# A change to a kernel

A Trainium2 kernel in Tile. Each change is traced through the code before it is run; then its result is given, and at the end why.

## The inputs

From the reference program:

~~~python
D_MODEL = 1024
BATCH = 1
SEQ = 2048
DEPTH = 2
GRID_W = 64
CTX_LEN = 256
EPS = 1e-6
POOL_GROUPS = 4
POOL_WINDOWS = (2, 4, 8, 16)
POOL_WIDTH = D_MODEL // 4
POOL_GROUP_DIM = POOL_WIDTH // POOL_GROUPS
HEAD_DIM = 128
N_Q_HEADS = (D_MODEL - POOL_WIDTH) // HEAD_DIM
N_KV_HEADS = 2
ATT_WIDTH = N_Q_HEADS * HEAD_DIM
KV_WIDTH = N_KV_HEADS * HEAD_DIM
Q_BLOCK = 128
ROPE_THETA = 10000.0
ROPE_FREQS = HEAD_DIM // 4
EVEN_SPLITS = (POOL_WIDTH, 2 * POOL_WIDTH, 2 * POOL_WIDTH + ATT_WIDTH,
               2 * POOL_WIDTH + ATT_WIDTH + KV_WIDTH, 2 * POOL_WIDTH + ATT_WIDTH + 2 * KV_WIDTH)
EVEN_IN = 2 * POOL_WIDTH + 2 * ATT_WIDTH + 2 * KV_WIDTH
EVEN_MIX = POOL_WIDTH + ATT_WIDTH
HY_ORDER = 2
HY_WIDTH = 3 * D_MODEL // 4
HY_EMB = 33
HY_BANDS = (HY_EMB - 1) // 2
HY_HIDDEN = 64
HY_DECAY_TARGET = 1e-2
HY_FAST_DECAY = 0.3
HY_SLOW_DECAY = 1.5
FN_WIDTH = D_MODEL - HY_WIDTH
ODD_IN = (HY_ORDER + 2) * HY_WIDTH + 2 * FN_WIDTH
ODD_MIX = HY_WIDTH + FN_WIDTH
~~~

The reference program's inputs, by name, type and shape:

~~~text
x: float32 [1, 2048, 1024]
c: float32 [1, 1024]
ctx: float32 [1, 256, 1024]
c_ctx: float32 [1024]
w_mod: float32 [2, 1024, 3072]
b_mod: float32 [2, 3072]
norm_g: float32 [2, 1024]
ev_w_in: float32 [1, 1024, 2560]
ev_w_out: float32 [1, 1024, 1024]
pool_w: float32 [1, 4, 64, 64]
pool_scale: float32 [1, 256]
q_norm_g: float32 [1, 128]
k_norm_g: float32 [1, 128]
od_w_in: float32 [1, 1024, 3584]
od_w_out: float32 [1, 1024, 1024]
hy_conv_w: float32 [1, 3, 2304]
hy_conv_b: float32 [1, 2304]
hy_w1: float32 [1, 33, 64]
hy_b1: float32 [1, 64]
hy_w2: float32 [1, 64, 64]
hy_b2: float32 [1, 64]
hy_w3: float32 [1, 64, 3072]
hy_freq: float32 [1, 64]
hy_skip: float32 [1, 2, 768]
fn_w: float32 [1, 256, 256]
final_g: float32 [1024]
~~~

## The kernel

This version passes the check below. Parts that the changes do not touch are left out, as marked.

~~~python
import heapq
import math
from contextlib import ExitStack
import numpy as np
import concourse.bass as bass
import concourse.tile as tile
from concourse import mybir
from concourse._compat import with_exitstack
from concourse.masks import make_identity
F32 = mybir.dt.float32
F32R = mybir.dt.float32r
AF = mybir.ActivationFunctionType
# ... lines 13 to 16 left out
P = 128
D = 1024
KD = D // P
L = 2048
CTX = 256
NB = L // 512
EPS = 1e-6
HD = 128
# ... lines 25 to 28 left out
SCALE = HD ** -0.5
EV_IN = 2560
OD_IN = 3584
HW_ = 768
NCH = HW_ // P
# ... lines 34 to 39 stand in the diff
    "S2 S1 S4 T0 D S3 p S0 M T1 V3 E1 F E0 V4 E3 E4 N T2 T3 E2 Z T4",
    "T0 S0 S1 S3 T1 S2 T2 S4 M V0 E0 V1 E1 E3 F T3 V2 E2 E4 Z T4",
]
PK1 = {"c": 0, "c_ctx": 8, "b0": 16, "b1": 40, "g0": 64, "g1": 72, "ps": 80}
PK2 = {"cw": 0, "cb": 54, "skip": 72, "fr": 84}
PK = (PK1, PK2, PK1)
# ... lines 46 to 48 left out
def constants():
# ... lines 50 to 62 left out
    n2 = np.arange(N2, dtype=f64)
# ... lines 64 to 88 left out
    edge = np.ones((2, P, 16))
    for gi, win in enumerate(WINDOWS):
# ... lines 91 to 98 left out
    for gi, win in enumerate(WINDOWS):
# ... lines 100 to 106 left out
def fft16(v, X, T, inv, s=None):
    C = X.shape[3]
    R, I = (16, 0) if inv else (0, 16)
# ... lines 110 to 112 left out
    def at(A, start, *dims):
        a = A if isinstance(A, bass.AP) else A[:]
        return bass.AP(a.tensor, a.offset + start * C, [a.ap[0]] + [[x * C, n] for x, n in dims] + [[1, C]])
    ops = []
    def put(dst, fn):
        ops.append((fn, 0.07 + 1.05e-3 * math.prod(dst.shape[1:])))
# ... lines 119 to 132 left out
    add, sub = ALU.add, ALU.subtract
# ... lines 134 to 194 left out
def tile_net(ctx, tc, i, k, out, keep=None):
    nc = tc.nc
    v, s, g, pe, sy = nc.vector, nc.scalar, nc.gpsimd, nc.tensor, nc.sync
    keep = {} if keep is None else keep
    def pool(stack, name, bufs=1, space=None, **kw):
        if space is not None:
            kw["space"] = space
        return stack.enter_context(tc.tile_pool(name=name, bufs=bufs, **kw))
    def mv(dst, src, eng=None):
        (eng or sy).dma_start(dst.bitcast(F32) if dst.dtype == F32R else dst, src.bitcast(F32) if src.dtype == F32R else src)
    dr = pool(ctx, "dr", 1, DRAM)
    def dram(name, shape, dt=F32):
        t = dr.tile(list(shape), dt, name=name)
        keep[name] = t
        return t
    qT = [[dram(f"qT{h}{x}", (P, L)) for x in "hl"] for h in range(NH)]
    kTd = [[dram(f"kT{h}{x}", (P, NKEY)) for x in "hl"] for h in range(NKV)]
    vd = [dram(f"v{x}", (NKEY, NKV * HD)) for x in "hl"]
    sg0 = [dram(f"sg0_{m}", (P, L)) for m in range(8)]
    av = [dram(f"av{m}", (P, L)) for m in range(2)]
    y0d = dram("y0", (KD, P, L))
    x1d = dram("x1", (L, D))
    h1T = [[dram(f"h1T{b}_{m}", (P, 2, 512)) for m in range(KD)] for b in range(NB)]
    ud = [dram(f"u{m}", (P, L)) for m in range(18)]
    sg1 = [dram(f"sg1_{m}", (P, L)) for m in range(8)]
    fid = [dram(f"fi{m}", (P, L)) for m in range(2)]
    y1d = [dram(f"y1{x}", (len(kks), P, L)) for x, kks in (("e", EARLY), ("l", LATE))]
    def y1_part(kk):
        n, kks = (0, EARLY) if kk in EARLY else (1, LATE)
        return y1d[n][kks.index(kk)]
# ... lines 225 to 230 stand in the diff
    cp = pool(ctx, "cp")
    ident = cp.tile([P, P], F32, name="ident")
    make_identity(nc, ident)
    ones = cp.tile([P, P], F32, name="ones")
    g.memset(ones, 1.0)
    col1 = cp.tile([P, P], F32, name="col1")
    col2 = cp.tile([P, P], F32, name="col2")
# ... lines 238 to 241 left out
    def split_to(src, hi, lo, hi_eng, lo_eng):
        if hi_eng is s:
            s.copy(hi, src)
        else:
            hi_eng.tensor_copy(hi, src)
        lo_eng.tensor_sub(lo, src, hi.bitcast(F32))
    def mm3(acc, ah, al, bh, bl, first, last):
        pe.matmul(acc, ah, bh, start=first, stop=False)
        pe.matmul(acc, ah, bl, start=False, stop=False)
        pe.matmul(acc, al, bh, start=False, stop=last)
    class Event:
        t = None
    class Lane:
        def __init__(self):
            self.todo, self.free, self.ready, self.wait = [], 0.0, 0.0, None
        def add(self, gen):
            self.todo.append(gen)
        def took(self, now, us):
            self.free = max(self.free, now) + us
        def upto(self, now, t):
            any_ = False
            while self.todo:
# ... lines 264 to 271 left out
                if got is None:
                    self.todo.pop(0)
                elif isinstance(got, Event):
                    self.wait = got
                else:
                    self.took(now, got[0])
                    self.ready = self.free + got[1]
            return any_
    class Jobs:
# ... lines 281 to 283 left out
        def lane(self):
            self.lanes.append(Lane())
            return self.lanes[-1]
        def at(self, t, us, fn):
            heapq.heappush(self.later, (t, self.n, us, fn))
            self.n += 1
        def store(self, dst, src):
            self.late.append((dst, src))
# ... lines 292 to 294 left out
        def pump(self):
            more = True
            while more:
                more = False
                if self.later and self.later[0][0] <= self.now:
# ... lines 300 to 302 left out
                    more = True
# ... lines 304 to 309 left out
        def until(self, done):
            self.pump()
            while not done():
                times = [self.later[0][0]] if self.later else []
                for ln in self.lanes:
                    if ln.todo and (ln.wait is None or ln.wait.t is not None):
                        w = ln.ready if ln.wait is None else max(ln.ready, ln.wait.t)
                        times.append(max(ln.free, w) - self.ahead)
                self.flush()
                self.now = max(self.now, min(times))
                self.pump()
# ... lines 321 to 323 left out
    def load_wout(sp, wp, w, kks, dst, gb, wait=4.0, eng=sy, ve=v):
# ... lines 325 to 329 left out
        for x, kk in enumerate(kks):
# ... lines 331 to 333 left out
            raw = raws.pop(x)
            ve.tensor_mul(raw, raw, gb)
            wh = wp.tile([P, D], F32R, tag=f"woh{kk}", name=f"woh{kk}")
            wl = wp.tile([P, D], F32R, tag=f"wol{kk}", name=f"wol{kk}")
            s.copy(wh, raw)
            yield 1.2, 3.0
            ve.tensor_sub(wl, raw, wh.bitcast(F32))
            dst[kk] = wh, wl
            yield 1.2, 0.0
    def load_gate(wp, n):
        gb = wp.tile([P, D], F32, tag="gate", name=f"gate{n}", bufs=1)
        sy.dma_start(gb, gated[n].rearrange("(o a) b -> o (a b)", o=1).to_broadcast([P, D]))
        return gb
    def rstd_steps(sp, ss, n, tag, scale):
        var = sp.tile([P, n], F32, tag=tag + "va", name=tag + "va")
        v.tensor_scalar(out=var, in0=ss, scalar1=scale, scalar2=EPS, op0=ALU.mult, op1=ALU.add)
# ... lines 350 to 356 left out
        v.tensor_scalar(out=sd, in0=sd, scalar1=-0.5, scalar2=1.5, op0=ALU.mult, op1=ALU.add)
        v.tensor_mul(r, r, sd)
        yield r
    def normed_steps(sp, xs):
        nt = len(xs)
        ss = sp.tile([P, nt], F32, tag="ss", name="ss")
        for t in range(nt):
            jk = sp.tile([P, D], F32, tag="jk", name="jk", bufs=1)
            s.activation(jk, xs[t], AF.Square, accum_out=ss[:, t : t + 1])
        yield 0.0, 1.0 * nt
        for r in rstd_steps(sp, ss, nt, "n", 1.0 / D):
            if type(r) is tuple:
                yield r
        for t in range(nt):
            v.tensor_scalar(out=xs[t], in0=xs[t], scalar1=r[:, t : t + 1], scalar2=None, op0=ALU.mult)
        yield 0.7 * nt + 0.6, 0.5
    def modulated_steps(sp, pp, xs, gs, sh, emit, lo_eng):
        nt = len(xs)
        w = nt * P
        for m in range(KD):
            pt = pp.tile([P, 512], F32, tag="tp", name="tp")
            for t in range(nt):
                pe.transpose(pt[:, t * P : (t + 1) * P], xs[t][:, m * P : (m + 1) * P], ident)
            hf = sp.tile([P, 512], F32, tag="hf", name="hf")
            s.activation(hf[:, :w], pt[:, :w], AF.Identity, bias=sh[:, m : m + 1], scale=gs[:, m : m + 1])
# ... lines 382 to 394 stand in the diff
        eng.dma_start(raw, bass.AP(w.tensor, w.offset + kk * P * OD_IN + m0 * P, [[OD_IN, P], [(m1 - m0) * P, 2], [1, P]]))
    with ExitStack() as st, tc.manual_schedule(engines=EVERY):
        sp = pool(st, "a_sb", 2)
        wp = pool(st, "a_w", 16)
        pm = pool(st, "a_ps", 4, PSUM)
# ... lines 400 to 404 left out
        def load_tb(tb):
            if tb % 2 == 0:
                xt = sp.tile([P, 4, D], F32, tag="xt", name="xt", bufs=1)
# ... lines 408 to 418 left out
        def weights(c0, dst):
            raws = []
            for kk in range(KD + 4):
                if kk < KD:
                    raw = wp.tile([P, 256], F32, tag="raw", name="raw", bufs=6)
                    sy.dma_start(raw, i["ev_w_in"][0, kk * P : (kk + 1) * P, c0 : c0 + 256])
                    raws.append(raw)
                if kk > 3:
                    wh = wp.tile([P, 256], F32R, tag="wh", name="wh")
                    wl = wp.tile([P, 256], F32R, tag="wl", name="wl")
                    split_to(raws.pop(0), wh, wl, s, g)
                    dst.append((wh, wl))
                    yield 0.8, 0.0
        def norm_parts(xs):
            ss = sp.tile([P, 4], F32, tag="ss", name="ss")
            for t in range(4):
                jk = sp.tile([P, D], F32, tag="jk", name="jk", bufs=1)
                s.activation(jk, xs[t], AF.Square, accum_out=ss[:, t : t + 1])
                yield
            for r in rstd_steps(sp, ss, 4, "n", 1.0 / D):
                yield
            for t in range(4):
                v.tensor_scalar(out=xs[t], in0=xs[t], scalar1=r[:, t : t + 1], scalar2=None, op0=ALU.mult)
                if t == 1:
                    yield
        with ExitStack() as s2:
# ... lines 445 to 461 left out
            w1 = hc_.tile([66, P], F32, name="hw1")
            w2 = hc_.tile([P, P], F32, name="hw2")
# ... lines 464 to 472 left out
            for n, name in enumerate(("hy_freq", "hy_b1", "hy_b2")):
                src = i[name]
# ... lines 475 to 511 left out
                acc = pm.tile([P, 512], F32, tag="acc", name="macc")
# ... lines 513 to 540 left out
            def hidden(src, w):
                accs = []
                for b in range(2):
                    accs.append(pm.tile([P, 512], F32, tag="acc", name="facc"))
# ... lines 545 to 589 left out
            for half in range(2):
                h4 = hd2[half * 64 : half * 64 + 64].rearrange("p (a b) -> p a b", a=8)
                up, dn = slice(4 * half, 4 * half + 4), slice(4 - 4 * half, 8 - 4 * half)
# ... lines 593 to 600 left out
        hp = pool(st, "a_h", 18)
        class Aside:
            def __init__(self):
                self.todo, self.free, self.ready = [], 0.0, 0.0
            def add(self, gen):
                self.todo.append(gen)
# ... lines 607 to 616 left out
            def until(self, gen=None):
                while self.todo if gen is None else gen in self.todo:
                    self.step()
        now = [0.0]
# ... lines 621 to 625 left out
        def turn(xs, gs, sh, tiles, lo_eng=(v, v)):
# ... lines 627 to 690 left out
        def modulation():
# ... lines 692 to 698 left out
            def sums(blk):
                ac = acs.pop(blk)
                for e in range(2):
                    at = 2 * blk + e
                    pe.matmul(mc[:, at : at + 1], ac[:, e * P : (e + 1) * P], ones[:, 0:1], start=True, stop=True)
# ... lines 704 to 736 left out
        def mixer():
            invw = sp.tile([P, 2], F32, name="invw", bufs=1)
            sy.dma_start(invw, k["invw"])
            for m in range(2):
# ... lines 741 to 746 left out
                src = av[m].rearrange("p (a b) -> p a b", a=N2)
# ... lines 748 to 752 left out
                for c in range(2):
# ... lines 754 to 766 left out
                    w0, w1 = WINDOWS[2 * m], WINDOWS[2 * m + 1]
                    lo_s, hi_s = 8 - w1 // 2, 24 + w1 // 2
                    wid, cur = 1, u
                    while wid < w1:
                        hi_s -= wid
                        pr = slice(0, P) if wid < w0 else slice(64, P)
                        mid = (lo_s + hi_s) // 2
# ... lines 774 to 789 left out
                        acc = pm.tile([P, 512], F32, tag="acc", name="pacc")
                        pe.matmul(acc, bd, u[:, 8 + 8 * b : 16 + 8 * b, :].rearrange("p a b -> p (a b)"), start=True, stop=True)
                        y = sp.tile([P, 512], F32, tag="ev", name="py", bufs=3)
                        v.scalar_tensor_tensor(out=y.rearrange("p (a b) -> p a b", a=8), in0=acc.rearrange("p (a b) -> p a b", a=8), scalar=col1[:, PK1["ps"] + m : PK1["ps"] + m + 1],
                                               in1=sg[:, 8 * b : 8 * b + 8, c0 : c0 + 64],
                                               op0=ALU.mult, op1=ALU.mult)
# ... lines 796 to 799 left out
            acc = pm.tile([P, 512], F32, tag="acc", name="acc")
# ... lines 801 to 804 left out
        def cols(hT, w, m):
            acc = pm.tile([P, 512], F32, tag="acc", name="acc")
            cl = slice(m * P, (m + 1) * P)
# ... lines 808 to 810 left out
        def heads_part(hT, w, nt, tb, nm, dst, col0, accs=None):
# ... lines 812 to 816 left out
            for t in range(nt):
                acc = accs[t] if accs else rows(hT, w, t)
                s.copy(raw[:, t].rearrange("p h d -> p (h d)"), acc[:, :256])
                for h in range(2):
                    jk = sp.tile([P, HD], F32, tag="qjk", name="qjk", bufs=1)
# ... lines 822 to 827 left out
        def v_part(hT, w, nt, key0, accs=None):
# ... lines 829 to 838 left out
        def c_part(hT, w, mts, tb):
            for m, (kind, n) in enumerate(mts):
                acc = cols(hT, w, m)
                ev = sp.tile([P, 512], F32, tag="ev", name="ev", bufs=3)
# ... lines 843 to 871 left out
        accs = [pm.tile([P, 512], F32, tag="acc", name="acc") for _ in range(4)]
# ... lines 873 to 957 left out
        sp = pool(st, "f_u", 1, side="right")
# ... lines 959 to 1054 left out
        acc = pm.tile([P, 512], F32, tag="acc", name="oacc")
# ... lines 1056 to 1058 left out
    with ExitStack() as st:
        ptp = pool(st, "b_pt", 6)
        vp = pool(st, "b_v", 1)
        sp = pool(st, "b_sb", 2)
# ... lines 1063 to 1069 left out
        def load_k(kv):
# ... lines 1071 to 1073 left out
            for c in range(5):
                cl = slice(c * 512, c * 512 + span(c))
# ... lines 1076 to 1106 left out
        def scores(B, c):
# ... lines 1108 to 1112 left out
            cl = slice(c * 512, c * 512 + n)
# ... lines 1114 to 1163 left out
        def store():
            while stores:
                mv(*stores.pop())
# ... lines 1167 to 1238 left out
        with tc.manual_schedule(engines=EVERY):
# ... lines 1240 to 1252 left out
            before = None
            for n in range(len(blocks)):
# ... lines 1255 to 1258 left out
                for what in BLOCK[odd + 2 * len(ready)].split():
# ... lines 1260 to 1262 left out
                    elif x == "p":
                        next(prep, None)
                    elif x == "T":
                        turned(cur, c)
                    elif x == "V" and (odd and c < 3 or before):
                        values(key if odd and c < 3 else before, c)
                    elif x == "D" and before:
                        diagonals(before)
                    elif x == "N" and before:
                        finish(before)
                    elif nxt and x in "SMEZ":
                        if x == "S":
                            scores(nxt, c)
                        elif x == "M":
                            highest(nxt)
                        elif x == "E":
# ... lines 1279 to 1283 left out
                if odd:
                    before = key
                else:
                    if n == len(blocks) // 2:
                        load_v(1)
                    store()
                    prefetch(n + 4)
            values(before, 3)
            values(before, 4)
            diagonals(before)
            finish(before)
            store()
            while queue:
                fill()
    def squares(sp, pj, xs, tag="tp"):
        nt = len(xs)
        s2 = sp.tile([P, nt, 2], F32, tag="s2", name="s2")
        for t in range(nt):
            for x in range(2):
                jk = pj.tile([P, 512], F32, tag=tag, name="jk")
                s.activation(jk, xs[t][:, x * 512 : (x + 1) * 512], AF.Square, accum_out=s2[:, t, x : x + 1])
        yield 0.0, 1.3 * nt
        ss = sp.tile([P, nt], F32, tag="ss", name="ss")
        v.tensor_reduce(out=ss, in_=s2, axis=AX.X, op=ALU.add)
        for r in rstd_steps(sp, ss, nt, "n", 1.0 / D):
            if type(r) is tuple:
# ... lines 1310 to 1324 stand in the diff
    hts1 = {}
    def load_h(x):
        if x < len(STEPS):
            _, tb, kk = STEPS[x]
            y = x // GS * GS * 2 - 1 - x
            if x >= GS and x % GS <= HL:
# ... lines 1331 to 1336 left out
    def load_w(x):
        if x < len(STEPS) and x % GS < KD:
            gi, _, kk = STEPS[x]
            w = wts[gi, kk] = d_w.tile([P, 2, 4, P], F32R, tag="w", name="dw")
            mv(w.rearrange("p x a b -> p (x a b)"), wid[gi][kk].rearrange("p x a -> p (x a)"))
    with ExitStack() as st, tc.manual_schedule(engines=EVERY):
        sp = pool(st, "c_sb", 2)
        hp = pool(st, "c_h", 8)
        wp = pool(st, "c_w", 1)
        ep = pool(st, "c_e", 3)
# ... lines 1347 to 1351 left out
        jobs = Jobs()
        dve, ctl = jobs.lane(), jobs.lane()
        def load_xs(tb, x):
            x2 = sp.tile([P, 2, D], F32, tag="xt", name="cxt", bufs=4)
# ... lines 1356 to 1358 left out
        def split_y(t):
            if t < 16:
                src = ys.pop(t)
                y = yps[1].tile([P, 2, KD, P], F32R, tag="y", name="y2")
                s.copy(y[:, 0], src)
                v.tensor_sub(y[:, 1], src, y[:, 0].bitcast(F32))
                dve.took(jobs.now, 1.1)
# ... lines 1366 to 1371 left out
        def first_weights():
            for n, mt in enumerate(FIRST):
                for x in range(2):
                    kl = slice(4 * x, 4 * x + 4)
                    raw = ep.tile([P, 4, P], F32, tag="ev", name="craw")
                    sy.dma_start(raw, i["od_w_in"][0, x * 512 : (x + 1) * 512, mt * P : (mt + 1) * P].rearrange("(k p) c -> p k c", p=P))
# ... lines 1378 to 1380 left out
                if n == 0:
                    xs[1] = [load_xs(1, x) for x in range(2)]
        hts, free, turned_ = {}, {-1: Event()}, {}
        free[-1].t = 0.0
        def turn_one(tb, m):
# ... lines 1386 to 1394 stand in the diff
            jobs.store(h1T[tb][m], h)
            if m < KD - 1:
                jobs.at(jobs.now + 1.6, 0.43, lambda: turn_one(tb, m + 1))
            else:
                turned_[tb].t = jobs.now + 1.5
                if tb + 2 < NB:
                    xs[tb + 2] = [load_xs(tb + 2, x) for x in range(2)]
        def norm(tb):
# ... lines 1403 to 1406 left out
            for t in range(4):
                v.tensor_scalar(out=slabs[t], in0=slabs[t], scalar1=r[:, t : t + 1], scalar2=None, op0=ALU.mult)
# ... lines 1409 to 1411 left out
        def project0(tb):
            accs = [pp.tile([P, 512], F32, tag=f"acc{n}", name=f"cacc{n}") for n in range(4)]
            for ns in ((0, 1, 2, 3),) if tb < NB - 1 else ((0,), (1,), (2,), (3,)):
                for kk in range(KD):
                    jobs.until(lambda: turned_[tb].t is not None or len(hts[tb]) > kk + C_EARLY)
                    hi, lo = hts[tb][kk]
                    for n in ns:
                        mm3(accs[n], ws[n][0][:, kk, :], ws[n][1][:, kk, :], hi, lo, kk == 0, kk == KD - 1)
                    if kk < KD - 1:
                        jobs.pe(0.65 * len(ns))
# ... lines 1422 to 1434 stand in the diff
            u = per.tile([P, N2, P], F32, tag="u", name="u0")
            z = per.tile([P, N2, P], F32, tag="ct", name="z0")
            X = per.tile([P, 2, N2, P], F32, tag="B", name="X0")
            u0.append(u)
            Xs[0] = X
            w0, w1, w2, wb = (col2[:, x : x + 1] for x in (0, 18, 36, PK2["cb"]))
            for tb in range(2):
                yield columns[tb]
                sy.dma_start(u[:, 4 * tb : 4 * tb + 4, :], ud[0][:, tb * 512 : (tb + 1) * 512].rearrange("p (a b) -> p a b", a=4))
            yield 0.0, FIRST_Z
            def turn(slots):
# ... lines 1446 to 1448 left out
                zT = sp.tile([P, 4, P], F32, tag="zT", name="czT")
                s.copy(zT[:, : len(slots)], pt[:, : len(slots)])
                jobs.at(jobs.now + 1.3, 0.44 * len(slots), lambda: mm(slots, zT))
            def mm(slots, zT):
                for x in range(0, len(slots), 2):
                    acc = pm.tile([P, 2, 2, P], F32, tag="acc", name="ca")
                    for q in range(2):
                        for r in range(2):
                            pe.matmul(acc[:, r, q, :], dft[:, slots[x + q], r, :], zT[:, x + q, :], start=True, stop=True)
                    to = slice(slots[x], slots[x] + 2) if slots[x] < 15 else slice(15, None, -15)
                    s.copy(X[:, :, to, :], acc)
            def add(dst, src, w):
                v.scalar_tensor_tensor(out=dst, in0=src, scalar=w, in1=dst, op0=ALU.mult, op1=ALU.add)
            for tb, a, b, sets in ((1, 1, 7, ((1, 2, 3, 4), (5, 6))), (2, 7, 11, ((7, 8, 9, 10),)),
                                   (3, 11, 16, ((11, 12, 13, 14), (15, 0)))):
                yield columns[tb]
                s.activation(z[:, a:b], u[:, a:b], AF.Identity, bias=wb, scale=w1)
                if tb == 3:
                    s.activation(z[:, 0], u[:, 0], AF.Identity, bias=wb, scale=w1)
                yield 0.0, 0.5 + 0.12 * (b - a)
                add(z[:, a:b], u[:, a - 1 : b - 1], w0)
                if tb < 3:
                    add(z[:, a:b], u[:, a + 1 : b + 1], w2)
                else:
                    add(z[:, a : b - 1], u[:, a + 1 : b], w2)
                    add(z[:, 15, : P - 1], u[:, 0, 1:], w2)
                    add(z[:, 0, 1:], u[:, 15, : P - 1], w0)
                    add(z[:, 0], u[:, 1], w2)
# ... lines 1477 to 1486 left out
        tiles = {}
# ... lines 1488 to 1502 left out
        for tb in range(NB):
# ... lines 1504 to 1518 left out
            if tb == NB - 1:
                woside.close()
                per = pool(tables, "e_c", 1, side="right")
# ... lines 1522 to 1526 left out
                jobs.lane().add(next_weights())
            if tb:
                project0(tb - 1)
        for x in range(HL):
            load_h(x)
        project0(NB - 1)
        jobs.finish()
        for mt in FIRST:
            udone[mt].t = 0.0
    QK, QU = (g, sy, s)[QSEL % 3], (g, sy, s)[QSEL // 3]
    with ExitStack() as st, tc.manual_schedule(engines=EVERY):
        bp = pool(st, "e_b", 2)
        sp = pool(st, "e_sb", 2)
        ct = pool(st, "e_ct", 3)
        it = pool(st, "e_it", 1)
        idft = it.tile([P, N2, 2, P], F32, name="idft")
        took = [1]
        def third():
            took[0] += 1
            return (bp if (took[0] - 1) % 3 else per).tile([P, 2, N2, P], F32, tag="B", name=f"gB{took[0]}")
        p1 = pool(st, "e_p1", 2, PSUM)
        jobs = Jobs(AHEAD, SLOW)
        dve, ctl = jobs.lane(), jobs.lane()
# ... lines 1550 to 1562 left out
        cdone = {mt: Event() for mt in convs}
# ... lines 1564 to 1568 left out
                room[6 * (o + 1) + j] = gdone[n - 3] if before_[1] else s1done[units.index((before_[0], 1))]
                if o == 0:
                    room[j] = gdone[n - 3] if before_[1] else s1done[n - 2]
        cout, lastz, final = {}, [], Event()
        def conv(n):
# ... lines 1574 to 1602 stand in the diff
            g.dma_start(idft, k["idft"])
            yield 0.0, 0.0
        def s1(n):
            if n > 1:
                yield s4done[n - 2]
            yield zready[n]
            X = Xs[n] = third()
            z = zs.pop(n)
            zT = {}
            def turn(b):
                pt = p1.tile([P, 4, P], F32, tag="to", name="gt_")
                for q in range(4):
                    pe.transpose(pt[:, q, :], z[:, 4 * b + q, :], ident)
                zT[b] = sp.tile([P, 4, P], F32, tag="zT", name="zT")
                s.copy(zT[b], pt)
                jobs.at(jobs.now + 1.3, 1.75, lambda: mm(b))
            def mm(b):
# ... lines 1620 to 1622 left out
                for h in range(2):
                    acc = p1.tile([P, 2, 2, P], F32, tag="a", name="ga")
                    for q in range(2):
                        for r in range(2):
                            pe.matmul(acc[:, r, q, :], dft[:, 4 * b + 2 * h + q, r, :], zT[b][:, 2 * h + q, :], start=True, stop=True)
                    s.copy(X[:, :, 4 * b + 2 * h : 4 * b + 2 * h + 2, :], acc)
# ... lines 1629 to 1631 left out
        def s4(n):
            j, o = units[n]
            idx = o * NCH + j
            mt = 6 * (o + 1) + j
            yield cdone[mt]
            T, z = Ts.pop(n), cout.pop(mt)
            if o:
# ... lines 1639 to 1641 left out
                sg = per.tile([P, N2, P], F32, tag="ct", name="gsg")
                QK.dma_start(sg, sg1[j].rearrange("p (a b) -> p a b", a=N2))
                yield 0.0, 5.0
            def part(b):
                acc = p1.tile([P, 4, P], F32, tag="to", name="go")
# ... lines 1647 to 1649 left out
                jobs.at(jobs.now + (LAG if b else LAG0), 0.0, lambda: gated(b, acc))
# ... lines 1651 to 1678 left out
        def take_z(n):
            mt = units[n][0]
            yield cdone[mt]
            zs[n] = cout.pop(mt)
            zready[n].t = jobs.now
        def conv_units():
            for n, (j, o) in enumerate(units):
                yield s1done[n]
                X = Xs.pop(n)
                T = Ts[n] = third()
                Ks = {}
                def load_K(b):
                    Ks[b] = sp.tile([P, 2, 4, P], F32, tag="K", name="gK", bufs=4)
# ... lines 1692 to 1697 left out
                for b in range(4):
                    sl = slice(4 * b, 4 * b + 4)
# ... lines 1700 to 1712 left out
        s1lane, s4lane = jobs.lane(), jobs.lane()
# ... lines 1714 to 1719 left out
            if units[n][1] == 0:
                s1lane.add(take_z(n))
            s1lane.add(s1(n))
        dve.add(conv_units())
        os_, hs = ExitStack(), ExitStack()
# ... lines 1725 to 1731 stand in the diff
                    load_w(x + W_LOAD)
                if x % KD == 0:
                    accs = [pm.tile([P, 512], F32, tag=f"acc{n}", name=f"dacc{n}") for n in range(4)]
                hi, lo = hts1[x]
                w = wts[gi, kk]
                for n, acc in enumerate(accs):
                    mm3(acc, w[:, 0, n, :], w[:, 1, n, :], hi, lo, x % KD == 0, x % KD == KD - 1)
                load_h(x + HL)
                if x == len(STEPS) - 40:
                    for n in range(2):
                        sy.dma_start(M[n], fnd[:, n])
                if x == len(STEPS) - 1:
                    first_w.close()
                    gp = pool(hs, "h_g", 1, side="right")
                    fs_ = [gp.tile([P, N2, P], F32, tag="f", name="f")]
# ... lines 1747 to 1759 stand in the diff
        wo, raws, ys = {}, {}, {}
        def load_weights(n, w):
            mv(w, wod[n])
            wo[n] = w[:, 0], w[:, 1]
        def load_early(t):
            if t < SPLIT:
# ... lines 1766 to 1768 left out
        def terms(t):
            return EARLY[: NF if t < FEW else NE] if t < SPLIT else ()
        wx = pool(os_, "o_x", 1)
        with ExitStack() as fs:
# ... lines 1773 to 1779 left out
            fs_.append(wx.tile([P, N2, P], F32, tag="w", name="f1"))
            col, ncol, mid, f1k, altc = (modc[:, 2 * n : 2 * n + 2].unsqueeze(2) for n in range(5))
            altc = altc[:, 0]
            G = gp.tile([P, 2, 2, N2, 64], F32, tag="G", name="G")
            def fold(a, f):
                s.copy(G[:, 0, a, 0, 0:1], f[:, 0, 0:1])
                s.mul(G[:, 1, a, 0, 0:1], f[:, 0, 0:1], 0.0)
# ... lines 1787 to 1789 left out
                s.copy(f1k[:, a, :], f[:, 0, 64:65])
                dve.took(jobs.now, 2.5)
            sy.dma_start(fs_[1], fid[1].rearrange("p (a b) -> p a b", a=N2))
            sy.dma_start(altc, k["alt"][0:P].rearrange("(p o) -> p o", o=1))
            jobs.pe(FOLD)
            fold(0, fs_[0])
            jobs.pe(FOLD1)
            fold(1, fs_[1])
            gates = []
            def load_gates(e):
                sg = gp.tile([P, N2, P], F32, tag="f", name="hsg")
                sy.dma_start(sg, sg1[6 + e].rearrange("p (a b) -> p a b", a=N2))
# ... lines 1802 to 1813 left out
            for t0 in range(0, 8, 4):
                accs = [bank() for _ in range(4)]
# ... lines 1816 to 1838 left out
            for lb in range(2):
# ... lines 1840 to 1854 left out
                def sums(e):
                    Es = sp.tile([P, 4, P], F32, tag="zT", name="Es").rearrange("p a b -> p (a b)")
                    for x, b in enumerate((col, ncol)):
                        s.activation(Es.rearrange("p (a x b) -> p x a b", a=4, x=2)[:, x], EO[e][0].rearrange("p (a x b) -> p x a b", a=4, x=2)[:, x],
                                     AF.Identity, bias=b[:, e], scale=1.0)
                    jobs.at(jobs.now + HALF, 0.0, lambda: halves_of(e, Es))
# ... lines 1861 to 1890 left out
        with os_:
# ... lines 1892 to 1904 left out
                xt = sp.tile([P, 4, P], F32, tag="zT", name="ox").rearrange("p a b -> p (a b)")
# ... lines 1906 to 1912 left out
            def first_pass(t, wp):
                y = ys.pop(t)
                for nh in range(2):
# ... lines 1916 to 1919 left out
                    jobs.at(jobs.now + (ADDED if t >= FEW else ADDF), 0.0, lambda acc=acc, nh=nh: added(acc, t, nh))
            late_w = []
            def more_weights():
                if not late_w and all(ydone[6 + e].t is not None for e in range(2)):
# ... lines 1924 to 1926 left out
                    for kk in EARLY[NF:]:
                        late_w.append(wp.tile([P, 2, D], F32R, name=f"w{kk}"))
                        load_weights(kk, late_w[-1])
            with ExitStack() as ls:
# ... lines 1931 to 1933 left out
                accs = [(pm.tile([P, 512], F32, tag="acc", name="oacc"), t, nh) for t in range(2) for nh in range(2)]
                for kk in EARLY[:NF]:
                    for acc, t, nh in accs:
                        nl = slice(nh * 512, nh * 512 + 512)
# ... lines 1938 to 1940 left out
                for acc, t, nh in accs:
                    added(acc, t, nh)
                for t in range(2, FEW):
                    more_weights()
                    first_pass(t, yp if t + 1 < FEW else None)
            jobs.until(lambda: all(ydone[6 + e].t is not None for e in range(2)))
            more_weights()
            lp, yp = pool(os_, "o_l", 2), pool(os_, "o_y", 2)
            split_early(FEW, yp)
            def late_weights():
# ... lines 1951 to 1953 left out
                W = per.tile([P, 2, 2, D], F32R, tag="B", name="wo2")
                load_weights(LATE[0], W[:, 0])
                load_weights(LATE[1], W[:, 1])
                load_weights(LATE[2], ct.tile([P, 2, D], F32R, tag="ct", name="wo3"))
            wlane.add(late_weights())
            for t in range(FEW, SPLIT):
                first_pass(t, yp)
# ... lines 1961 to 1969 stand in the diff
            xs = {}
            def load_last(t):
                if t < 16:
                    if t % 4 == 0:
                        xs[t // 4] = bp.tile([P, 4, D], F32, tag="B", name="ixt")
                    sy.dma_start(xs[t // 4][:, t % 4], x1d[t * P : (t + 1) * P, :])
                    raw = raws[t] = sp.tile([P, 2, 4, P], F32, tag="K", name="oyk", bufs=4).rearrange("p a b c -> p (a b) c")
                    tl = slice(t * P, (t + 1) * P)
# ... lines 1978 to 1981 left out
            def split_last(t):
                if t < 16:
                    jobs.until(lambda: len(lastz) > t // 4)
                    raw = raws.pop(t)
                    y = lp.tile([P, 2, NL + 1, P], F32R, tag="y1", name="oy1")
                    for to, src in ((slice(NL), raw[:, :NL]), (NL, lastz[0][:, t])):
                        s.copy(y[:, 0, to], src)
                        v.tensor_sub(y[:, 1, to], src, y[:, 0, to].bitcast(F32))
                    dve.took(jobs.now, 0.7)
                    ys[t] = {kk: (y[:, 0, x], y[:, 1, x]) for x, kk in enumerate(LATE)}
                    more = EARLY[len(terms(t)) :]
                    if more:
                        ys[t].update(zip(more, planes(raw[:, NL : NL + len(more)], len(more), f"y{NE}", yp)))
            def last(t, xrow, ss, cuts):
                var, sd, r = (sp.tile([P, 1], F32, tag="n" + x, name="n" + x) for x in ("va", "sd", "r"))
                if len(cuts) > 1:
                    s.activation(ss[:, 0:1], ss[:, 0:1], AF.Identity, bias=ss[:, 1:2], scale=1.0)
                s.activation(sd, ss[:, 0:1], AF.Sqrt, bias=eps, scale=1.0 / D)
                e = (v, g)[LASTE]
                yield 0.0, LASTW
                e.tensor_scalar(out=var, in0=ss[:, 0:1], scalar1=1.0 / D, scalar2=EPS, op0=ALU.mult, op1=ALU.add)
                v.reciprocal(r, sd)
                e.tensor_scalar(out=sd, in0=r, scalar1=r, scalar2=var, op0=ALU.mult, op1=ALU.mult)
                e.scalar_tensor_tensor(out=r, in0=sd, scalar=3.0, in1=r, op0=ALU.subtract, op1=ALU.mult)
                yield 0.0, LASTR
                for c in cuts:
                    v.scalar_tensor_tensor(out=xrow[:, c], in0=xrow[:, c], scalar=r, in1=fg[:, c], op0=ALU.mult, op1=ALU.mult)
                    jobs.store(outr[:, t, c], xrow[:, c])
                yield 1.2, 0.0
            sums_ = {}
            def summed(acc, xrow, t, nh):
                c = slice(nh * 512, (nh + 1) * 512)
                v.tensor_add(xrow[:, c], acc, xrow[:, c])
                dve.took(jobs.now, 0.6)
                cuts = [slice(0, 512), slice(512, D)] if t == 15 else [slice(0, D)]
# ... lines 2017 to 2058 left out
~~~

## The check

Each version is built for the chip and then run in the instruction-level simulator with its race detector on. The run must end, and the outputs must be finite and agree with the reference within bounds. A version can fail by a data race, a semaphore race, a deadlock, NaN or inf, wrong values, a read of memory that it has not written, or a refusal by the build. The simulator fills memory that was never written with NaN and refuses most reads of bytes that still belong to an earlier tile. Tile gives a tile its slot at its first write; tiles of one tag take their slots in the order in which the code first writes them, while other ready work may be reordered; a deadlock over slots is found when the kernel is built.

## Change 1, to the kernel above

~~~diff
--- before.py
+++ after.py
@@ -34,6 +34,7 @@
 N2 = 16
 WINDOWS = (2, 4, 8, 16)
 EARLY, LATE = (0, 1, 2, 6, 7), (3, 4, 5)
+FIRST = (0, 1, 6, 7)
 BLOCK = [
     "T0 p S0 S1 F S2 S3 S4 M T1 f p F D V3 V4 E1 N E3 T2 E0 T3 p E4 E2 F T4 Z",
     "T0 S0 S1 T1 S2 S3 p S4 M p F V0 E3 E0 T2 V1 E1 p F T3 T4 E2 V2 E4 Z",
@@ -225,6 +226,7 @@
     specd = [[dram(f"spec{j}_{o}", (P, 2, N2, P)) for o in range(2)] for j in range(NCH)]
     wid = [[dram(f"wi{gi}_{kk}", (P, 2, 512)) for kk in range(KD)] for gi in range(6)]
     wevd, wod = ([dram(f"w{x}{kk}", (P, 2, D)) for kk in range(KD)] for x in "eo")
+    firstd = [dram(f"first{mt}", (P, P)) for mt in range(18)]
     hdd = dram("hdd", (8, 64, 4, P))
     fnd = dram("fn", (P, 2, 2, 256))
     gated = [dram(f"gate{n}", (KD, P)) for n in range(2)]
@@ -382,13 +384,12 @@
             hi, lo = emit(m)
             split_to(hf[:, :w], hi[:, :w], lo[:, :w], v, lo_eng[m % 2])
             yield 1.3, 0.0
-    LASTE, LASTR, GATE2, FOLD1, HALF, SUM0, SUM1, ADDF, FEW, LASTW, IN_C, FFT_N, FFT_LATE, HL, DR, DE, EW0, EW1, SPLIT, SUMMED, QSEL, CV0, CV1, CV2, CV3, COL, NW0, NW1, FIRST_Z, MORE, X0_SQ, X0_STEP, TRAIL, C_EARLY, A_TURN, A_SLOW, A_AHEAD, A_W, A_PACE, LAG0, FOLD, WAIT, AHEAD, LAG, APART, LOW, W_LOAD, W_HIGH, W_LOW, ADDED, SLOW = 0, 0.5, 5, 6, 1.5, 0.2, 1.5, 3, 9, 3.5, 25, 6, 4, 3, 4, 4, 8.0, 2.5, 15, 0.5, 1, 14, 12, 8, 15, 5, 24, 0, 20.0, 8, [7, 7, 11, 11], (0, 0, 0, 0, 2, 2, 2, 2), 11, 1, 2.5, 0.25, 3.5, 4, 1.05, 7, 2, 6.0, 2.5, 5, 5, 2, 6, 6, 4, 8, 1.02
+    LASTE, LASTR, GATE2, FOLD1, HALF, SUM0, SUM1, ADDF, FEW, LASTW, IN_C, FFT_N, FFT_LATE, HL, DR, DE, EW0, EW1, SPLIT, SUMMED, QSEL, CV0, CV1, CV2, CV3, CV_N, CV_S, DE_, COL, NW0, NW1, FIRST_Z, MORE, X0_SQ, X0_STEP, TRAIL, C_EARLY, A_TURN, A_SLOW, A_AHEAD, A_W, A_PACE, LAG0, FOLD, WAIT, AHEAD, LAG, APART, LOW, W_LOAD, W_HIGH, W_LOW, ADDED, SLOW = 0, 0.5, 5, 6, 1.5, 0.2, 1.5, 3, 9, 3.5, 25, 6, 4, 3, 4, 4, 8.0, 2.5, 15, 0.5, 1, 0.3, 4.5, 8, 10, 5, 1.7, 5, 5, 24, 0, 20.0, 8, [7, 7, 11, 11], (0, 0, 0, 0, 2, 2, 2, 2), 11, 1, 2.5, 0.25, 3.5, 4, 1.05, 7, 2, 6.0, 2.5, 5, 5, 2, 6, 6, 4, 8, 1.02
     xr = i["x"][0].rearrange("(p b) d -> p b d", b=N2)
     outr = out[0].rearrange("(p b) d -> p b d", b=N2)
     ET = mybir.EngineType
     EVERY = {ET.PE, ET.DVE, ET.Activation, ET.Pool, ET.SP}
-    FIRST = (0, 1, 6, 7)
-    MGROUPS = [(2, 8, 12, 18), (3, 9, 13, 19), (4, 10, 14, 20), (5, 11, 15, 21), (24, 25, 26, 27), (16, 22, 17, 23)]
+    MGROUPS = [(2, 8, 12, 18), (3, 9, 13, 19), (4, 10, 14, 20), (5, 11, 15, 21), (16, 22, 24, 25), (17, 23, 26, 27)]
     def load_columns(raw, gi, kk, half, eng=sy):
         m0, m1 = MGROUPS[gi][2 * half : 2 * half + 2]
         w = i["od_w_in"]
@@ -1310,15 +1311,64 @@
                 yield r
         yield r
     udone = {mt: Event() for mt in range(28)}
-    def keep_cols(jobs, ep, mt, acc, tb):
+    edges = {}
+    def taps(mt):
+        return *(col2[:, 18 * x + mt : 18 * x + mt + 1] for x in range(3)), ud[mt].rearrange("p (a b) -> p a b", a=N2)
+    def add_to(dst, src):
+        g.dma_start(dst, src, accum_op=ALU.add)
+    def keep_cols(jobs, ep, mt, acc, tb, up=True):
         bl = slice(tb * 512, (tb + 1) * 512)
         ev = ep.tile([P, 512], F32, tag="ev", name="dev")
-        if mt < 18 or mt in (24, 25):
+        if 0 < mt < 18:
+            s.copy(ev, acc)
+            jobs.at(jobs.now + CV0, 0.0, lambda: short_conv(jobs, ep, mt, ev.rearrange("p (a b) -> p a b", a=4), tb, up))
+        elif mt < 18 or mt in (24, 25):
             s.copy(ev, acc)
             jobs.store((ud[mt] if mt < 18 else fid[mt - 24])[:, bl], ev)
         else:
             s.activation(ev, acc, AF.Silu)
             jobs.store(sg1[mt - 18 if mt < 24 else mt - 20][:, bl], ev)
+    def short_conv(jobs, ep, mt, u, tb, up):
+        w0, w1, w2, o = taps(mt)
+        n0 = 4 * tb
+        first, final_ = (0, NB - 1) if up else (NB - 1, 0)
+        wn, wf = (w0, w2) if up else (w2, w0)
+        next_, other = (3, 0) if up else (0, 3)
+        own, of = (slice(1, 4), slice(0, 3)) if up else (slice(0, 3), slice(1, 4))
+        mid = ep.tile([P, 4, P], F32, tag="ev", name="dm")
+        s.activation(mid, u, AF.Identity, bias=col2[:, PK2["cb"] + mt : PK2["cb"] + mt + 1], scale=w1)
+        far = nextfar()
+        s.mul(far, u, wf)
+        def sums():
+            v.scalar_tensor_tensor(out=mid[:, own], in0=u[:, of], scalar=wn, in1=mid[:, own], op0=ALU.mult, op1=ALU.add)
+            if tb == first:
+                edges[mt] = ep.tile([P, P], F32, tag="eb", name="deb", bufs=4)
+            else:
+                v.tensor_add(mid[:, other], mid[:, other], edges[mt])
+            s.mul(edges[mt], u[:, next_], wn)
+            jobs.lanes[0].took(jobs.now, 0.8)
+        def put():
+            sy.dma_start(o[:, n0 : n0 + 4], mid)
+            if tb == first:
+                sy.dma_start(firstd[mt], far[:, other])
+        def more():
+            x = int(tb == first)
+            if up:
+                add_to(o[:, n0 - 1 + x : n0 + 3], far[:, x:])
+            else:
+                add_to(o[:, n0 + 1 : n0 + 5 - x], far[:, : 4 - x])
+            if tb == final_:
+                to0, to15 = (edges[mt], firstd[mt]) if up else (firstd[mt], edges[mt])
+                add_to(o[:, 0, 1:], to0[:, : P - 1])
+                add_to(o[:, 15, : P - 1], to15[:, 1:])
+                del edges[mt]
+        jobs.at(jobs.now + CV_S, 0.0, sums)
+        jobs.at(jobs.now + CV1, 0.0, put)
+        jobs.at(jobs.now + CV2, 0.0, more)
+    fars = []
+    def nextfar():
+        fars.append(fars.pop(0))
+        return fars[-1]
     STEPS = [(gi, tb, kk) for gi in range(len(MGROUPS)) for tb in range(NB)[:: 1 - gi % 2 * 2] for kk in range(KD)[:: 1 - gi % 2 * 2]]
     GS = NB * KD
     tables, first_w = ExitStack(), ExitStack()
@@ -1386,9 +1436,9 @@
             pt = pt_.tile([P, 512], F32, tag="tp", name="tp")
             for t in range(4):
                 pe.transpose(pt[:, t * P : (t + 1) * P], xs[tb][t // 2][:, t % 2, m * P : (m + 1) * P], ident)
-            hf = sp.tile([P, 512], F32, tag="hf", name="hf", bufs=1)
+            h = hp.tile([P, 2, 512], F32R, tag="h", name="ch")
+            hf = h[:, 1].bitcast(F32)
             s.activation(hf, pt, AF.Identity, bias=mod[1][:, m : m + 1], scale=gsc[1][:, m : m + 1])
-            h = hp.tile([P, 2, 512], F32R, tag="h", name="ch")
             split_to(hf, h[:, 0], h[:, 1], v, v)
             dve.took(jobs.now, 1.1)
             hts[tb].append((h[:, 0], h[:, 1]))
@@ -1422,13 +1472,43 @@
                 for n in ns:
                     if n == 0 and tb > 1:
                         s.copy(u0[0][:, 4 * tb : 4 * tb + 4, :], accs[n].rearrange("p (a b) -> p a b", a=4))
+                    elif n == 0:
+                        keep_cols(jobs, ep, 0, accs[n], tb)
                     else:
-                        keep_cols(jobs, ep, FIRST[n], accs[n], tb)
+                        first_conv(n, FIRST[n], accs[n].rearrange("p (a b) -> p a b", a=4), tb)
                 if 0 in ns:
                     columns[tb].t = jobs.now + 0.65 * len(ns) + COL
                 if 3 in ns:
                     free.setdefault(tb, Event()).t = jobs.now
                 jobs.pe(0.65 * len(ns))
+        before = {}
+        def first_conv(n, mt, u, tb):
+            w0, w1, w2, o = taps(mt)
+            n0 = 4 * tb
+            mid = ep.tile([P, 4, P], F32, tag="ev", name="cm")
+            s.activation(mid, u, AF.Identity, bias=col2[:, PK2["cb"] + mt : PK2["cb"] + mt + 1], scale=w1)
+            low = ep.tile([P, P], F32, tag="cl", name="cl", bufs=2)
+            s.mul(low, u[:, 0], w2)
+            def rest():
+                for to, of, w in ((slice(1, 4), slice(0, 3), w0), (slice(0, 3), slice(1, 4), w2)):
+                    v.scalar_tensor_tensor(out=mid[:, to], in0=u[:, of], scalar=w, in1=mid[:, to], op0=ALU.mult, op1=ALU.add)
+                if tb:
+                    v.tensor_add(mid[:, 0], mid[:, 0], before[n])
+                else:
+                    before[n] = ep.tile([P, P], F32, tag=f"cb{n}", name="cb", bufs=1)
+                s.mul(before[n], u[:, 3], w0)
+                dve.took(jobs.now, 1.4)
+                jobs.store(o[:, n0 : n0 + 4], mid)
+                if tb == 0:
+                    jobs.store(firstd[mt], low)
+                jobs.at(jobs.now + 4.0, 0.0, edge)
+            def edge():
+                if tb:
+                    add_to(o[:, n0 - 1], low)
+                if tb == NB - 1:
+                    add_to(o[:, 0, 1:], before[n][:, : P - 1])
+                    add_to(o[:, 15, : P - 1], firstd[mt][:, 1:])
+            jobs.at(jobs.now + 1.3, 0.0, rest)
         columns = [Event() for _ in range(NB)]
         u0 = []
         def first_unit():
@@ -1574,29 +1654,10 @@
             mt = convs[n]
             yield udone[mt]
             yield cdone[convs[n - 1]]
-            u = per.tile([P, N2, P], F32, tag="u", name="cu")
-            QU.dma_start(u, ud[mt].rearrange("p (a b) -> p a b", a=N2))
-            yield 0.0, CV0
             if mt in room:
                 yield room[mt]
             o = cout[mt] = (per if mt < 6 else ct).tile([P, N2, P], F32, tag="ct", name="co")
-            s.activation(o, u, AF.Identity, bias=col2[:, PK2["cb"] + mt : PK2["cb"] + mt + 1],
-                         scale=col2[:, 18 + mt : 19 + mt])
-            yield 0.0, 2.2
-            for a in (0, 8):
-                t = sp.tile([P, 8, P], F32, tag="tap", name="tap", bufs=1)
-                s.mul(t, u[:, a : a + 8], col2[:, mt : mt + 1])
-                yield 0.0, 1.2
-                if a == 0:
-                    g.dma_start(o[:, 1:9], t, accum_op=ALU.add)
-                    yield 0.0, CV1
-                else:
-                    g.dma_start(o[:, 9:], t[:, :7], accum_op=ALU.add)
-                    g.dma_start(o[:, 0, 1:], t[:, 7, : P - 1], accum_op=ALU.add)
-            s.mul(u, u, col2[:, 36 + mt : 37 + mt])
-            yield 0.0, CV2
-            g.dma_start(o[:, :15], u[:, 1:], accum_op=ALU.add)
-            g.dma_start(o[:, 15, : P - 1], u[:, 0, 1:], accum_op=ALU.add)
+            QU.dma_start(o, ud[mt].rearrange("p (a b) -> p a b", a=N2))
             yield 0.0, CV3
             cdone[mt].t = jobs.now
         def load_idft():
@@ -1725,7 +1786,9 @@
         mp = pool(os_, "o_m", 2)
         M = [mp.tile([P, 2, 256], F32, tag="m", name=f"M{x}") for x in range(2)]
         with ExitStack() as ps:
-            ep = pool(ps, "d_e", DE)
+            ep = pool(ps, "d_e", DE_)
+            u8 = per.tile([P, N2, P], F32, tag="u", name="far")
+            fars.extend(u8[:, 4 * x : 4 * x + 4] for x in range(4))
             pm = pool(ps, "d_ps", 1, PSUM)
             for x, (gi, tb, kk) in enumerate(STEPS):
                 if x + W_LOAD >= KD:
@@ -1747,13 +1810,14 @@
                     sy.dma_start(fs_[0], fid[0].rearrange("p (a b) -> p a b", a=N2))
                 if x % KD == KD - 1:
                     for mt, acc in zip(MGROUPS[gi], accs):
-                        keep_cols(jobs, ep, mt, acc, tb)
+                        keep_cols(jobs, ep, mt, acc, tb, gi % 2 == 0)
                 jobs.pe(2.6)
-                if x % GS == 0 and x:
+                if x % GS == CV_N and x > GS:
                     for mt in MGROUPS[gi - 1]:
                         udone[mt].t = jobs.now
             jobs.pe(0.5)
             jobs.pe(0.5)
+            jobs.until(lambda: not edges)
             for mt in MGROUPS[-1]:
                 udone[mt].t = jobs.now
         NF, NE = 3, len(EARLY)
@@ -1961,9 +2025,9 @@
             jobs.pe(ADDED)
             jobs.until(lambda: final.t is not None and all(kk in wo for kk in LATE) and ydone[LATE[-2]].t is not None)
             jobs.flush()
-            fg = sp.tile([P, D], F32, tag="tap", name="fg", bufs=1)
+            jf = per.tile([P, 2, D], F32, tag="u", name="jk")
+            junk, fg = jf[:, 0], jf[:, 1]
             sy.dma_start(fg, i["final_g"].rearrange("(o d) -> o d", o=1).to_broadcast([P, D]))
-            junk = per.tile([P, D], F32, tag="u", name="jk")
             eps = modc[:, 12:13]
             g.memset(eps, EPS)
             s.mul(fg, fg, -0.5)
~~~

### Trace

1. Hunks in order:
 - `FIRST` moves to module level.
 - New DRAM tiles `firstd[mt]`, (P, P).
 - New constants, read off by position: CV0=0.3, CV1=4.5, CV2=8, CV3=10, CV_N=5, CV_S=1.7, DE_=5, COL=5. `MGROUPS` 4 and 5 are regrouped.
 - `keep_cols` sends `0 < mt < 18` to the new `short_conv`, which uses tag "ev" (`mid`), tag "eb" (bufs=4), the `fars` slices and accumulating DMAs into `ud`.
 - `turn_one`: `hf` becomes `h[:, 1]`.
 - `project0`: new `first_conv`, with tags "ev" (pool bufs 3), "cl" (bufs=2) and "cb{n}".
 - `conv` becomes one load.
 - `d_e` gets 5 bufs, `u8` takes `per` tag "u", `udone` fires at `x % GS == 5`, and an `until(not edges)` is added.
 - `fg` and `junk` share one "u" tile.

2. `MGROUPS`: `load_columns` steps by `(m1 - m0) * P`. Pairs (16,22), (24,25), (17,23), (26,27) give 6, 1, 6, 1 blocks, all inside 3584 columns. fid[0] is read at the last step, and mt 24 is in group 4, stored a group earlier. Nothing breaks here.

3. Does `short_conv` compute the same taps?
 - Up, tb=0: `mid[1:4] += w0*u[0:3]`, far = w2*u, `o[0:3] += far[1:4]`, edge = w0*u[3].
 - Up, tb=1: edge is added to mid[0], and `o[3:7] += far[0:4]`.
 - Up, tb=3: `o[11:15] += far`, `o[0,1:] += edge[:127]`, `o[15,:127] += firstd[1:]`, where firstd = w2*u[0]. This matches the unit-0 code (`z[:, 15, : P - 1]`, `z[:, 0, 1:]`).
 - Down, tb=3: far = w0*u, `o[13:16] += far[0:3]`. tb=2: `o[9:13] += far`. tb=0 reverses the two wrap sources. The sums are right.

4. Overlapping accumulates in HBM lose additions unless each waits for the earlier one's semaphore. Here `o` is a tile of the DRAM pool `dr`, so the framework's tracking inserts those waits. `put` is traced at +4.5 and `more` at +8, so reads follow writes in the code.

5. `turn_one`: `split_to(hf, h[:,0], h[:,1], v, v)` writes lo over its own source at identical addresses, after hi was copied. The subtraction is elementwise and has two inputs, and a VectorE `tensor_tensor` has no 2-port mode, so no half is overwritten early. Values hold.

6. `fars`: four slices of `u8`. Three are taken per column block, and the next block comes 8 steps (20.8 us) later, past `more` at about +8. `udone` for a group is set at x=37, 69, ..., six steps after its last block, so also past `more`. The last group waits by `jobs.until(lambda: not edges)`; its only convolved member is 17, whose entry `more` deletes. "eb" holds 3 live tiles of 4.

7. Slots of tag "ev" in `d_e`, DE_=5. First block of group 0, (2, 8, 12, 18), all at one `jobs.now` = T:
 - ev2, ev8, ev12 by `s.copy(ev, acc)`, ev18 by Silu: 4 slots.
 - Three `short_conv` calls are queued at T+0.3. Each opens a `mid` by `s.activation(mid, u, ...)`.
 - `sums` is queued at `jobs.now + CV_S`, so its key is at least T+2.0. The heap pops by time, so all three T+0.3 entries come first.
 The code therefore writes 4 + 3 = 7 tiles before any `sums`.

8. Which of them can be released?
 - ev18: its only reader is its store, independent of later ScalarE work, so it can go.
 - ev2, ev8, ev12: read by `s.mul(far, u, wf)`, but last by `sums`: the VectorE `scalar_tensor_tensor` and the ScalarE `s.mul(edges[mt], u[:, next_], wn)`.
 - mid2 and mid8: last read by `put`, after `sums`.
 mid2 takes slot 5 and mid8 takes ev18's slot. mid12 finds ev2, ev8, ev12, mid2 and mid8 live: six tiles for five slots.

9. Does anything free one without ScalarE passing mid12? The block is under `tc.manual_schedule(engines=EVERY)`, and `EVERY` includes Activation. If the written order per engine is kept, ScalarE's queue is: mid2, far, mid8, far, mid12, far, then `s.mul(edges[2])`. The Trainium skill's PSUM page states that the ScalarE queue is strict FIFO. mid12 needs ev2's release, which needs the edge multiply behind mid12. mid2 needs VectorE's sum and then `put` on the sync queue. That route deserves its own check.

10. Route through mid2: its VectorE `scalar_tensor_tensor` reads ev2 and mid2, both written, and has no ScalarE input behind mid12. At tb=first no `tensor_add` follows, but `s.mul(edges...)` does not touch mid2. `put` then stores mid2 on `sy`, which would free mid2. In step 8 mid2 was counted as tied up; corrected, it can be freed if the VectorE and `sy` queues hold nothing earlier that waits on ScalarE work behind mid12. Between T+0.3 and T+4.8, however, the DVE lane carries `conv_units`, and `s1` puts `s.copy(zT[b], pt)` and `s.copy(X...)` on ScalarE, whose results feed later VectorE work. Any such VectorE item or sync load between closes the cycle. Later blocks add `tensor_add(mid, edges)`, whose edges were written a block earlier.

11. Tag "cl" in `first_conv`, bufs=2. At tb=0, n=1,2,3 run without a `jobs.pe`, so low1, low2 and low3 are all written by ScalarE before any `rest`. low3 waits for low1's release, which is `jobs.store(firstd[mt], low)`, queued after the store of mid1, which needs VectorE's taps. `turn_one` repeats every 1.6 us. One landing inside the 1.3 us before `rest` puts its VectorE split ahead of the taps, while the ScalarE `hf` write feeding it sits behind low3. That is a cycle: low3, hf, split, taps, store mid1, store low1, low3. For tb=1 and 2, low1 is freed only by `edge`, at least 5.3 us after, on the gpsimd queue. The left-out lines of `Jobs` hide the exact interleaving.

12. Tail: `jf` [P,2,D] is 8192 bytes, the size of the former `u`. The far slices are done by then, `fg` is loaded before use, and `junk` is write-only scratch. Fine.

13. Weighing: the arithmetic, the DRAM order and the first writes hold. Two tags are short by one slot while ScalarE's written order runs ahead of the release: "cl" (3 in 2) and "ev" (6 in 5). Both cycles need interleaved work that the printed job times make likely but do not prove. The "cl" one would be met first. The forecast is a slot deadlock found at build.

Verdict before the run: it deadlocks (chance of passing: 42 in 100).

### Result

The version deadlocked.

~~~text
DeadlockException: Deadlock detected!
Tile y0_22743 (needed by I-22744, InstDMACopy from kernel.py::1051) is waiting for a slot of tag 'y' of pool 'c_ya' (bufs=2); all of that tag's slots are held by y0_22392, y0_22470.
Tile cl_22725 (needed by I-22726, InstActivation from kernel.py::1491) is waiting for a slot of tag 'cl' (without tag= or offset=, a tile's tag is its name) of pool 'c_e' (bufs=2); all of that tag's slots are held by cl_22717, cl_22721.
If the tiles on a line above must be live at the same time, raise bufs= for their tag or give some of them another tag.
  line 2119, in kernel: with tile.TileContext(nc, schedule_with_timeline_sim=True) as tc:
~~~

## Why change 1 failed

Another version passed the same check. Against the failing version (the hunks that bear on the fault; 4 others are left out):

~~~diff
--- before.py
+++ after.py
@@ -1321,7 +1321,7 @@
         ev = ep.tile([P, 512], F32, tag="ev", name="dev")
         if 0 < mt < 18:
             s.copy(ev, acc)
-            jobs.at(jobs.now + CV0, 0.0, lambda: short_conv(jobs, ep, mt, ev.rearrange("p (a b) -> p a b", a=4), tb, up))
+            convlane[0].add(short_conv(jobs, ep, mt, ev.rearrange("p (a b) -> p a b", a=4), tb, up))
         elif mt < 18 or mt in (24, 25):
             s.copy(ev, acc)
             jobs.store((ud[mt] if mt < 18 else fid[mt - 24])[:, bl], ev)
@@ -1335,18 +1335,19 @@
         wn, wf = (w0, w2) if up else (w2, w0)
         next_, other = (3, 0) if up else (0, 3)
         own, of = (slice(1, 4), slice(0, 3)) if up else (slice(0, 3), slice(1, 4))
+        yield 0.0, CV0
         mid = ep.tile([P, 4, P], F32, tag="ev", name="dm")
         s.activation(mid, u, AF.Identity, bias=col2[:, PK2["cb"] + mt : PK2["cb"] + mt + 1], scale=w1)
         far = nextfar()
         s.mul(far, u, wf)
-        def sums():
-            v.scalar_tensor_tensor(out=mid[:, own], in0=u[:, of], scalar=wn, in1=mid[:, own], op0=ALU.mult, op1=ALU.add)
-            if tb == first:
-                edges[mt] = ep.tile([P, P], F32, tag="eb", name="deb", bufs=4)
-            else:
-                v.tensor_add(mid[:, other], mid[:, other], edges[mt])
-            s.mul(edges[mt], u[:, next_], wn)
-            jobs.lanes[0].took(jobs.now, 0.8)
+        yield 0.0, CV_S
+        v.scalar_tensor_tensor(out=mid[:, own], in0=u[:, of], scalar=wn, in1=mid[:, own], op0=ALU.mult, op1=ALU.add)
+        if tb == first:
+            edges[mt] = ep.tile([P, P], F32, tag="eb", name="deb", bufs=4)
+        else:
+            v.tensor_add(mid[:, other], mid[:, other], edges[mt])
+        s.mul(edges[mt], u[:, next_], wn)
+        jobs.lanes[0].took(jobs.now, 0.8)
         def put():
             sy.dma_start(o[:, n0 : n0 + 4], mid)
             if tb == first:
@@ -1487,7 +1487,7 @@
             n0 = 4 * tb
             mid = ep.tile([P, 4, P], F32, tag="ev", name="cm")
             s.activation(mid, u, AF.Identity, bias=col2[:, PK2["cb"] + mt : PK2["cb"] + mt + 1], scale=w1)
-            low = ep.tile([P, P], F32, tag="cl", name="cl", bufs=2)
+            low = ep.tile([P, P], F32, tag="cl", name="cl", bufs=3)
             s.mul(low, u[:, 0], w2)
             def rest():
                 for to, of, w in ((slice(1, 4), slice(0, 3), w0), (slice(0, 3), slice(1, 4), w2)):
~~~

For tb 0 to 2, `project0` runs `first_conv` for n = 1, 2, 3 with no `jobs.pe` between. Each call writes `low = ep.tile(... tag="cl", name="cl", bufs=2)` at once, by `s.mul(low, u[:, 0], w2)`. Its release comes later: `rest` is queued at `jobs.now + 1.3`. At tb 0 the release is `jobs.store(firstd[mt], low)`. At later tb it is the `edge` accumulate. So ScalarE meets three writes for two slots. The message shows this: cl_22725 waits, cl_22717 and cl_22721 hold, ids four apart, the spacing of one call's two tiles and two instructions.

The message adds the other half: a DMA load I-22744 needs a 'y' slot held by y0_22392 and y0_22470. Likely, the stores that free `cl` stand behind that load in the sync queue, while the reads that free a 'y' slot stand behind the blocked activation on ScalarE. The load's line and the flush of stores are left out, so this link is inferred.

The rule is from the message and the description of the check: a tile takes its slot at first write, in written order, and two slots cannot hold three live tiles. `bufs=3` cures it: the three writes fit, and the next block comes at least 8 × 4 × 0.65 = 20.8 later (12.35 for the first call of the last block, whose columns run one at a time), against 5.3 for `edge`.

On a chip. The build stops while the instructions are being ordered, so no program exists and nothing reaches a chip.

The trace in hindsight. The forecast was right. Step 11 decided it: "low1, low2 and low3 are all written by ScalarE before any `rest`", three tiles in two slots. Its closing chain, "low3, hf, split, taps, store mid1, store low1, low3", is not the reported one. The message pairs `cl` with a 'y' slot wanted by a DMA load. That chain rested on a guessed interleaving, as the step admits.

Step 6 has "Three are taken per column block"; that holds for groups 0 to 3, but groups 4 and 5 take one each (16 and 17).

The "ev" doubt of steps 7 to 10 stays not run: the build stopped earlier. The passing version lacks that pattern: `short_conv` became a lane generator, so one call's taps and edge multiply are issued before the next call's `mid`.

To carry over. When a loop body defers the reader that frees a tile, count how many tiles of that tag the loop writes before the first deferred job runs, and compare with `bufs`; then look for loads in the storing queue that wait on the blocked engine.
